# Hybrid transformer block: delta-rule scan, latent attention, layer norm and feed-forward

A Trainium2 kernel in Tile, and a series of changes to it. Each change is traced through the code, then its result is given.

The kernel runs one block over 1024 tokens of width 1024, with eight heads per branch, in phases that open and close stacks of SBUF and PSUM pools. Float32 operands are split by `split` into a high and a low F32R part, and most products add the three terms listed in `HL` in PSUM. `dn_unit` forms the decayed key-key and key-query blocks `an` for four 128-token chunks of a head and spills them to DRAM, and a GpSimd elimination over `nl` inverts the 64 by 64 blocks before the scan. `scores` and `values` compute causal softmax attention from `qn`, `kn` and `qr`, the softmax with query rows on partitions. No semaphore is written by hand in the printed code: Tile derives the waits from the tiles that each instruction reads and writes, and it holds back the first write of a reused slot until the earlier tile's accessors are done.

## The inputs

The reference program's inputs, by name, type and shape:

~~~text
x: float32 [1, 1024, 1024]
p: float32 [1, 1, 1024, 256]
positions: int32 [1, 1024]
w_in: float32 [1, 1024, 6864]
conv_w: float32 [1, 4, 3072]
dn_a_log: float32 [1, 8]
dn_dt_bias: float32 [1, 8]
dn_norm_w: float32 [1, 128]
q_norm_w: float32 [1, 384]
w_uq: float32 [1, 384, 8, 192]
kv_norm_w: float32 [1, 256]
w_uk: float32 [1, 256, 8, 128]
w_uv: float32 [1, 256, 8, 128]
w_br_dn: float32 [1, 1024, 1024]
w_br_mla: float32 [1, 1024, 1024]
w_o: float32 [1, 1024, 1024]
ln1_g: float32 [1, 1024]
ln1_b: float32 [1, 1024]
w_ffn_in: float32 [1, 1024, 5632]
w_ffn_out: float32 [1, 2816, 1024]
w_ple: float32 [1, 256, 1024]
w_ple_gate: float32 [1, 1024, 1024]
ln2_g: float32 [1, 1024]
ln2_b: float32 [1, 1024]
~~~

## The kernel

This version passes the check below. Parts that the changes do not touch are left out, as marked.

~~~python
from contextlib import ExitStack
import concourse.bass as bass
import concourse.tile as tile
from concourse import mybir
from concourse._compat import with_exitstack
F32 = mybir.dt.float32
F32R = mybir.dt.float32r
BF16 = mybir.dt.bfloat16
I32 = mybir.dt.int32
AF = mybir.ActivationFunctionType
ALU = mybir.AluOpType
AX = mybir.AxisListType
PSUM = bass.MemoryType.PSUM
DRAM = bass.MemoryType.DRAM
P = 128
S = 1024
D = 1024
NT = S // P
KT = D // P
H = 8
CQ = 384
CKV = 256
RD = 64
HID = 2816
NHID = HID // P
ALPHA = 2.0 ** 0.25
SCALE = 192.0 ** -0.5
MAGIC = 12582912.0
TWO_PI_PARTS = (6.28125, 0.00193500518798828125, 3.019915981956752e-07)
@with_exitstack
def tile_hybrid_block(ctx: ExitStack, tc: tile.TileContext, A: dict):
    nc = tc.nc
    def pool(stack, name, **kw):
        return stack.enter_context(tc.tile_pool(name=name, bufs=1, reuse_waits="tile", **kw))
    def split(src, hi, lo):
        nc.scalar.copy(hi, src)
        nc.vector.tensor_tensor(lo, src, hi.bitcast(F32), ALU.subtract)
    dram = pool(ctx, "dram", space=DRAM)
    qe_d = dram.tile([H, P, NT, P], F32, name="qe_d")
    ke_d = dram.tile([H, P, NT, P], F32, name="ke_d")
    ktok_d = dram.tile([H, P, NT, P], F32, name="ktok_d")
    vp_d = dram.tile([H, P, NT, P], F32, name="vp_d")
    an_d = dram.tile([H, P, NT, 2, P], F32, name="an_d")
    n_d = dram.tile([P, 64, 64], F32, name="n_d")
    u_d = dram.tile([P, 64, 64], F32, name="u_d")
    v11_d = dram.tile([64, 64, 64], F32, name="v11_d")
    z_d = dram.tile([H, P, S], F32, name="z_d")
    gdn_d = dram.tile([KT, P, S], F32, name="gdn_d")
    gml_d = dram.tile([KT, P, S], F32, name="gml_d")
    om_d = [dram.tile([H, P, 512], F32, name=f"om_d{i}") for i in range(2)]
    pw_d = dram.tile([NT, P, D], F32, name="pw_d")
    acc_d = dram.tile([NT, P, D], F32, name="acc_d")
    HH = NHID // 2
    xf_d = {n: [dram.tile([P, 512], F32, name=f"xf_d{n}_{k}") for k in range(HH)] for n in range(1, 8)}
    ym_d = [dram.tile([KT, P, 512], F32, name=f"ym_d{i}") for i in range(2)]
    qr_d = dram.tile([H, P, S], F32R, name="qr_d")
    qkv_d = [[dram.tile([P, S], F32, name=f"{n}_d{h}") for h in range(H)] for n in ("dq", "dk", "dv")]
    lat_d = {n: [dram.tile([P, k, S], F32R, name=f"{n}_d{i}") for i in range(2)] for n, k in (("cq", 3), ("ckv", 2), ("kr", 1))}
    const = pool(ctx, "const")
    masks = const.tile([P, 4, P], F32, name="masks")
    nc.sync.dma_start(out=masks, in_=A["masks"])
    ident, m_gt, m_le, m_neg = (masks[:, i] for i in range(4))
    m_gt_r = const.tile([P, P], F32R, name="m_gt_r")
    nc.scalar.copy(m_gt_r, m_gt)
    ident_b = const.tile([P, P], BF16, name="ident_b")
    nc.vector.tensor_copy(ident_b, ident)
    neg_b = const.tile([P, P], BF16, name="neg_b")
    nc.vector.tensor_copy(neg_b, m_neg)
    ones = const.tile([P, P], F32, name="ones")
    nc.vector.memset(ones, 1.0)
    ones_r = const.tile([P, P], F32R, name="ones_r")
    nc.scalar.copy(ones_r, ones)
    half = const.tile([P, 64], F32, name="half")
    nc.vector.memset(half, 0.5)
    nhalf = const.tile([P, 64], F32, name="nhalf")
    nc.vector.memset(nhalf, -0.5)
    cw = const.tile([P, 24, 4], F32, name="cw")
    nc.scalar.dma_start(out=cw, in_=A["conv_w"])
    dnw = const.tile([P, 1], F32, name="dnw")
    nc.scalar.dma_start(out=dnw, in_=A["dn_norm_w"])
    ssq = const.tile([P, H, NT], F32, name="ssq")
    ssk = const.tile([P, H, NT], F32, name="ssk")
    sk = const.tile([P, H, NT], F32, name="sk")
    ck = const.tile([P, H, NT], F32, name="ck")
    beta = const.tile([P, NT, H], F32, name="beta")
    eg = const.tile([P, NT, H], F32, name="eg")
    egd = const.tile([P, NT, H], F32, name="egd")
    egl = const.tile([P, NT, H], F32, name="egl")
    g_hl = const.tile([P, 2, NT, H], F32R, name="g_hl")
    xs = ExitStack()
    xp = pool(xs, "xp", side="right")
    xT = [[[xp.tile([P, 512], F32R, name=f"xT{i}_{k}_{n}") for n in range(2)] for k in range(KT)] for i in range(2)]
    wp_s = ExitStack()
    wpool = pool(wp_s, "wmain", side="right")
    lat = ExitStack()
    latp = pool(lat, "lat", side="right")
    cqT = [latp.tile([P, 3, S], F32R, name=f"cqT{i}") for i in range(2)]
    ckvT = [latp.tile([P, 2, S], F32R, name=f"ckvT{i}") for i in range(2)]
    krT = [latp.tile([P, S], F32R, name=f"krT{i}") for i in range(2)]
    ps1 = ExitStack()
    psf = pool(ps1, "psf", space=PSUM, side="right")
    psb_s = ExitStack()
    psb = pool(psb_s, "psb", space=PSUM)
    def bank(i):
        return psb.tile([P, 512], F32, name="ABCD"[i], bufs=1)
    def s_tile(tag="s"):
        return psf.tile([P, 512], F32, name=tag, bufs=2)
    HL = ((0, 0), (0, 1), (1, 0))
    def half_w(i):
        return wpool.tile([P, 4, P], F32R, name=f"w{i}", bufs=4)
    def load_w(src):
        st = wpool.tile([P, KT, P], F32, name="wst", bufs=2)
        nc.sync.dma_start(out=st, in_=src)
        w = []
        for q in range(2):
            w.append([half_w(i) for i in range(2)])
            split(st[:, q * 4:q * 4 + 4], *w[q])
        return w
    def gate_out(m):
        return (AF.Silu if m < 8 else AF.Sigmoid), (z_d, gdn_d, gml_d)[m // 8][m % 8]
    def gate_tile(m, w=None):
# ... lines 122 to 128 left out
        zo = wpool.tile([P, S], F32, name="zo", bufs=2)
# ... lines 130 to 133 left out
    NF = 3
# ... lines 135 to 140 left out
    for k in range(KT):
        fst = []
        for m in range(NF if k % 2 == 0 else 0):
            st = pw1.tile([P, CQ], F32, name="cn", bufs=3)[:, 0:256].rearrange("p (k a) -> p k a", k=2)
            nc.scalar.dma_start(out=st, in_=A["w_main"][24 + m][:, k:k + 2])
            fst.append(st)
        xst = wpool.tile([P, S], F32, name="zo" if k % 2 == 0 else "wst", bufs=2)
# ... lines 148 to 161 left out
    def lat_w(off, wd):
        out = []
        for k in range(KT):
            wst = pw1.tile([P, 384], F32, name="wst", bufs=3)
            nc.sync.dma_start(out=wst[:, 0:wd], in_=A["w_lat"][:, k, off:off + wd])
            hl = [pw1.tile([P, 384], F32R, name=f"wA{i}", bufs=8) for i in range(2)]
            split(wst[:, 0:wd], hl[0][:, 0:wd], hl[1][:, 0:wd])
            out.append(hl)
        return out
    wA = lat_w(0, 336)
    for m in (2, 0, 1):
        zo = wpool.tile([P, S], F32, name="zo", bufs=2)
        for n in range(2):
            ns = slice(n * 512, (n + 1) * 512)
            nc.scalar.activation(zo[:, ns], fps[m][n], AF.Silu)
        nc.scalar.dma_start(out=z_d[m], in_=zo)
    wn = pp.tile([P, CQ + CKV], F32, name="wn")
    nc.scalar.dma_start(out=wn[:, 0:CQ], in_=A["q_norm_w"].partition_broadcast(P))
    nc.scalar.dma_start(out=wn[:, CQ:], in_=A["kv_norm_w"].partition_broadcast(P))
    alog = pp.tile([P, 2, H], F32, name="alog")
    nc.scalar.dma_start(out=alog[:, 0], in_=A["dn_a_log"].partition_broadcast(P))
    nc.scalar.dma_start(out=alog[:, 1], in_=A["dn_dt_bias"].partition_broadcast(P))
    invf = pp.tile([P, 32], F32, name="invf")
    nc.scalar.dma_start(out=invf, in_=A["inv_freq"].partition_broadcast(P))
    posi = pp.tile([P, NT], I32, name="posi")
    nc.scalar.dma_start(out=posi, in_=A["positions"])
    posf = pp.tile([P, NT], F32, name="posf")
    nc.vector.tensor_copy(posf, posi)
    ang = pp.tile([P, NT, 32], F32, name="ang")
    nc.vector.tensor_tensor(ang, posf.unsqueeze(2).broadcast_to([P, NT, 32]),
                            invf.unsqueeze(1).broadcast_to([P, NT, 32]), ALU.mult)
    inv2pi = 0.15915494309189535
    kk = pp.tile([P, NT, 32], F32, name="kk")
# ... lines 195 to 199 left out
    trig = pp.tile([P, 2, NT, 32], F32, name="trig")
    cos, sin = trig[:, 0], trig[:, 1]
    lim = 3.1415925
    wrap = pp.tile([P, NT, 32], F32, name="wrap")
    nc.vector.tensor_scalar(wrap, ang, 1.5707963267948966, None, op0=ALU.is_gt)
    cang = pp.tile([P, 2, NT, 32], F32, name="cang")
# ... lines 206 to 209 left out
    trigq = pp.tile([P, 2, NT, 32], F32, name="trigq")
    nc.vector.tensor_scalar(trigq, trig, SCALE, None, op0=ALU.mult)
    kr_raw = pp.tile([P, NT, RD], F32, name="kr_raw")
    ba = pp.tile([P, NT, 16], F32, name="ba")
    for off, wd, c0, n, dst in ((0, 336, CQ, 2, ckvT), (336, 384, 0, 3, cqT)):
# ... lines 215 to 217 left out
        for t in range(NT):
# ... lines 219 to 227 left out
            ms = pp.tile([P, 1], F32, name="ms", bufs=3)
            cn = pw1.tile([P, CQ], F32, name="cn", bufs=3)[:, 0:nl_]
            nc.scalar.activation(cn, ps[:, 0:nl_], AF.Square, accum_out=ms)
            rs = pp.tile([P, 1], F32, name="rs", bufs=3)
# ... lines 232 to 239 left out
    def rope(out1, out2, t1, t2, c, s, tmp):
        nc.vector.tensor_tensor(out1, t1, c, ALU.mult)
        nc.vector.tensor_tensor(tmp, t2, s, ALU.mult)
        nc.vector.tensor_tensor(out1, out1, tmp, ALU.subtract)
        nc.vector.tensor_tensor(out2, t2, c, ALU.mult)
        nc.vector.tensor_tensor(tmp, t1, s, ALU.mult)
        nc.vector.tensor_tensor(out2, out2, tmp, ALU.add)
    kr2 = pp.tile([P, NT, 2, RD], F32, name="kr2")
    rtmp = pp.tile([P, NT, 32], F32, name="rtmp")
# ... lines 249 to 257 left out
    e1 = pp.tile([P, NT, H], F32, name="e1")
# ... lines 259 to 261 left out
    xa = pp.tile([P, NT, H], F32, name="xa")
    nc.vector.tensor_tensor(xa, ba[:, :, 8:16], alog[:, 1].unsqueeze(1).broadcast_to([P, NT, H]), ALU.add)
    na = pp.tile([P, NT, H], F32, name="na")
    nc.vector.scalar_tensor_tensor(na, xa, -1.0, xa, op0=ALU.mult, op1=ALU.min)
    y = pp.tile([P, NT, H], F32, name="y")
    nc.scalar.activation(y, na, AF.Exp)
    den = pp.tile([P, NT, H], F32, name="den")
    nc.vector.tensor_scalar(den, y, 2.0, None, op0=ALU.add)
    nc.vector.reciprocal(den, den)
    sa = pp.tile([P, NT, H], F32, name="sa")
    nc.vector.tensor_tensor(sa, y, den, ALU.mult)
    s2 = pp.tile([P, NT, H], F32, name="s2")
    nc.vector.tensor_tensor(s2, sa, sa, ALU.mult)
    acc = pp.tile([P, NT, H], F32, name="acc")
# ... lines 276 to 281 left out
    nea = pp.tile([P, H], F32, name="nea")
    nc.scalar.activation(nea, alog[:, 0], AF.Exp)
    g = pp.tile([P, NT, H], F32, name="g")
# ... lines 285 to 291 left out
    gcs = pp.tile([P, NT, H], F32, name="gcs")
# ... lines 293 to 300 left out
    wq = [pb.tile([P, 3, 512], F32R, name=f"wq{i}") for i in range(2)]
    for k in range(3):
        st = wpool.tile([P, 512], F32, name="wst", bufs=2)
        nc.sync.dma_start(out=st, in_=A["w_uq_rope"][:, k])
        split(st, wq[0][:, k], wq[1][:, k])
    SPILL = {2: [("kr", krT, 0), ("kr", krT, 1)], 3: [("cq", cqT, 0)], 4: [("cq", cqT, 1)]}
    for t in range(NT):
# ... lines 308 to 313 left out
        with tc.high_priority():
# ... lines 315 to 322 left out
            qro = pb.tile([P, H, RD], F32, name="qro", bufs=2)
            qtmp = pb.tile([P, H, 32], F32, name="qtmp", bufs=1)
# ... lines 325 to 327 left out
            stk = pb.tile([P, H, 2, RD], F32R, name="stk", bufs=2)
            split(qro, stk[:, :, 0], stk[:, :, 1])
            qt = pb.tile([P, H, P], F32R, name="qt", bufs=2)
# ... lines 331 to 345 left out
    def r_tile(tag, shape, dt=F32):
        return rp_.tile(shape, dt, name=tag, bufs=1)
    def g_tile(nm):
        return g2.tile([P, 512], F32, name=nm, bufs=1)
    xq = {(r, c): [[xT[i][r * 4 + k][c] for k in range(4)] for i in range(2)] for r in range(2) for c in range(2)}
    for nm in ("T1", "T2", "T3"):
        xq[nm] = [[tp0.tile([P, 512], F32R, name=f"{nm}{i}{k}") for k in range(4)] for i in range(2)]
# ... lines 353 to 355 left out
    for k in range(4):
# ... lines 357 to 365 left out
        nc.vector.tensor_tensor(tf[1], x22, tf[0], ALU.subtract)
        nc.gpsimd.tensor_tensor(tf[2], x22, x12, ALU.subtract)
        nc.gpsimd.tensor_tensor(t4[k], tf[1], x21, ALU.subtract)
        for nm, v in zip(("T2", "T1", "T3"), (tf[1], tf[0], tf[2])):
            split(v, *[xq[nm][i][k] for i in range(2)])
    gate_tile(7)
    for k in range(4):
        hl = [xp.tile([P, 512], F32R, name=f"xT{i}_{k}_1") for i in range(2)]
        split(t4[k], *hl)
        for i in range(2):
            xq["T4"][i].append(hl[i])
    def quarter(src, neg=False):
        hl = [half_w(i) for i in range(2)]
        if neg:
            nc.scalar.mul(hl[0], src, -1.0)
            nc.vector.scalar_tensor_tensor(hl[1], src, -1.0, hl[0].bitcast(F32), op0=ALU.mult, op1=ALU.subtract)
        else:
            split(src, hl[0], hl[1])
        return hl
    def wsum(nm, x, y, op):
        v = g_tile(nm).rearrange("p (k a) -> p k a", k=4)
        nc.gpsimd.tensor_tensor(v, x, y, op)
        return v
    npair, nbank = [0], [0]
    def pair(ma, mb, done, first=False, last=False):
# ... lines 391 to 393 left out
        for r, m in enumerate((ma, mb)):
            st = wpool.tile([P, KT, P], F32, name="wst", bufs=2) if par == 0 else \
                g2.tile([P, S], F32, name=f"raw{r}", bufs=1).rearrange("p (k a) -> p k a", k=KT)
            nc.sync.dma_start(out=st, in_=A["w_main"][m])
            raw += [st[:, 0:4], st[:, 4:8]]
            pre.append(r_tile(f"c{2 + r}", [P, S]) if last else wpool.tile([P, S], F32, name="zo", bufs=2) if par == 0 else g2.tile([P, S], F32, name=f"pre{r}", bufs=1))
# ... lines 400 to 403 left out
        def prod(w, key):
            bk = bank(nbank[0] % 4)
            nbank[0] += 1
            x = xq[key]
            for k in range(4):
                for j, (a, b) in enumerate(HL):
                    nc.tensor.matmul(bk, w[a][:, k], x[b][k], start=(k == 0 and j == 0), stop=(k == 3 and j == 2))
            return bk
        def add(out, x, y):
            nc.vector.tensor_tensor(out, x, y, ALU.add)
        w1, w2, w4 = (lambda: quarter(a11)), (lambda: quarter(a12)), (lambda: quarter(a22, True))
        w3, w7 = (lambda: quarter(wsum("S3", a12, s2, ALU.subtract))), (lambda: quarter(wsum("S3", a11, a21, ALU.subtract)))
        def seventh():
            p7 = prod(w7(), "T3")
            add(c22, p7, c22 if first else c12)
            add(c21, p7, c21)
        if first:
# ... lines 421 to 426 left out
            seventh()
        elif last:
            nc.scalar.copy(c21, prod(quarter(s2), "T2"))
            add(c12, prod(quarter(s1), "T1"), c21)
# ... lines 431 to 447 left out
    def conv(u, m, v):
        acc = r_tile("c3", [P, S])
        nc.scalar.activation(acc, v, AF.Copy, scale=cw[:, m, 3:4])
        for d in (1, 2, 3):
            nc.vector.scalar_tensor_tensor(acc[:, d:], v[:, 0:S - d], cw[:, m, 3 - d:4 - d], acc[:, d:], op0=ALU.mult, op1=ALU.add)
        nc.scalar.activation(acc, acc, AF.Silu)
        nc.sync.dma_start(out=qkv_d[m // H][m % H], in_=acc)
    def gate(u, m, v):
        fn, dst = gate_out(m - 24)
        nc.scalar.activation(v, v, fn)
        nc.sync.dma_start(out=dst, in_=v)
    def dn_unit(h, hf):
        t0, ns = hf * 4, slice(hf * 512, (hf + 1) * 512)
        us4 = slice(t0, t0 + 4)
        kq = r_tile("c0", [P, 2, 512]) if hf == 0 else g2.tile([P, 2, 512], F32, name="kq", bufs=1)
        nc.sync.dma_start(out=kq[:, 0], in_=qkv_d[1][h][:, ns])
# ... lines 464 to 467 left out
        for which in (0, 1):
# ... lines 469 to 471 left out
            if which == 0:
                nc.scalar.copy(ktok, tp)
                sq = r_tile("e3", [P, 4, P])
                nc.scalar.activation(sq, tp, AF.Square)
                nc.vector.tensor_reduce(ssk[:, h, us4], sq, axis=AX.X, op=ALU.add)
            else:
                sq = r_tile("e3", [P, 4, P])
                for t in range(4):
                    nc.scalar.activation(sq[:, t], tp[:, t], AF.Square, accum_out=ssq[:, h, t0 + t:t0 + t + 1])
        nc.sync.dma_start(out=ktok_d[h, :, us4], in_=ktok)
        nc.vector.tensor_scalar(ssk[:, h, us4], ssk[:, h, us4], 1e-6, None, op0=ALU.add)
        nc.gpsimd.tensor_tensor(sk[:, h, us4], ssk[:, h, us4], half[:, 0:4], ALU.pow)
        nc.vector.reciprocal(ck[:, h, us4], ssk[:, h, us4])
        nc.vector.tensor_tensor(ck[:, h, us4], ck[:, h, us4], beta[:, us4, h], ALU.mult)
        tp = s_tile("t").rearrange("p (t a) -> p t a", t=4)
        for t in range(4):
            nc.tensor.transpose(tp[:, t], vT[:, t * P:(t + 1) * P], ident)
        nc.vector.tensor_tensor(vp, tp, sk[:, h, us4].unsqueeze(2).broadcast_to([P, 4, P]), ALU.mult)
        nc.sync.dma_start(out=vp_d[h, :, us4], in_=vp)
        gm = r_tile("c2", [P, 2, 4, P], F32R)
        for i in range(2):
            nc.gpsimd.tensor_tensor(gm[:, i], m_le.unsqueeze(1).broadcast_to([P, 4, P]),
                                    g_hl[:, i, us4, h].bitcast(F32).unsqueeze(2).broadcast_to([P, 4, P]), ALU.mult)
        dps = s_tile().rearrange("p (t a) -> p t a", t=4)
        for i in range(2):
            nc.tensor.matmul(dps, m_gt_r, gm[:, i], start=i == 0, stop=i == 1)
        dm = r_tile("e4", [P, 4, P])
        nc.scalar.activation(dm, dps, AF.Exp)
        eps_ = s_tile().rearrange("p (t a) -> p t a", t=4)
        for i in range(2):
            nc.tensor.matmul(eps_, ones_r, gm[:, i], start=i == 0, stop=i == 1)
        er = r_tile("e5", [P, 4, P])
        nc.scalar.activation(er, eps_, AF.Exp)
        for t in range(4):
            nc.vector.scalar_tensor_tensor(dm[:, t], dm[:, t], ck[:, h, t0 + t:t0 + t + 1], m_le, op0=ALU.mult, op1=ALU.mult)
        ke = r_tile("e6", [P, 4, P])
        for dst, which, spill in ((ke, 0, ke_d), (er, 1, qe_d)):
            nc.gpsimd.tensor_tensor(dst, er, kq[:, which].rearrange("p (t a) -> p t a", t=4), ALU.mult)
            nc.sync.dma_start(out=spill[h, :, us4], in_=dst)
        an = r_tile("c1", [P, 4, 2, P])
        for u in range(2):
            gp = s_tile().rearrange("p (t b a) -> p t b a", t=2, b=2)
            for t in range(2):
                c0 = slice((u * 2 + t) * P, (u * 2 + t + 1) * P)
                nc.tensor.matmul(gp[:, t], kq[:, 0, c0], kq[:, :, c0], start=t == 0, stop=t == 1)
            us = slice(u * 2, u * 2 + 2)
            nc.vector.tensor_tensor(an[:, us], gp, dm[:, us].unsqueeze(2).broadcast_to([P, 2, 2, P]), ALU.mult)
        nc.sync.dma_start(out=an_d[h, :, us4], in_=an)
        for b in range(2):
            bs = slice(b * 64, b * 64 + 64)
            l0 = b * 64 + h * 8 + t0
            nc.sync.dma_start(out=n_d[l0:l0 + 4].rearrange("t j i -> j t i"), in_=an[bs, :, 0, bs])
    gates = [(24 + m, 24 + m + 1) for m in range(NG0, 24, 2)]
    dn_units = []
    NGB, UPP = (1, 1, 2, 4), 2
# ... lines 527 to 531 left out
    for n, o in enumerate(order):
        if n == 0:
            with tc.issue_after(p1b_end.ins):
                pair(*o[:3], True)
        else:
            pair(*o[:3], n < 2, n == len(order) - 1)
        for _ in range(UPP):
            if dn_units:
                dn_unit(*dn_units.pop(0))
        if len(o) > 3:
            dn_units += [(o[3] + u // 2, u % 2) for u in range(4)]
    latp = pool(rest, "lat2")
    ckvT = [latp.tile([P, 2, S], F32R, name=f"ckvT{i}") for i in range(2)]
    cqT = [latp.tile([P, 3, S], F32R, name=f"cqT{i}") for i in range(2)]
    krT = [latp.tile([P, S], F32R, name=f"krT{i}") for i in range(2)]
    for nm, v in (("ckv", ckvT), ("cq", cqT), ("kr", krT)):
        for i in range(2):
            nc.gpsimd.dma_start(out=v[i].unsqueeze(1) if nm == "kr" else v[i], in_=lat_d[nm][i])
    g2_s.close()
    wp_s.close()
    xs.close()
    psb_s.close()
    p3 = ExitStack()
    ip = pool(p3, "inv", side="right")
    p4 = ExitStack()
    bp4 = pool(p4, "attnB", side="right")
    pp4 = pool(p4, "ple0", side="right")
    ap = pool(p4, "attnA", side="right")
    def wsplit(src, st, w):
        nc.sync.dma_start(out=st, in_=src)
        split(st, w[0], w[1])
        return w
    vals, st_q = {}, {}
    def p_tile():
        return psa.tile([P, 512], F32, name="p", bufs=1)
    def proj_v(h, pst):
        if h % 2 == 0:
            wv = wsplit(A["w_uv"][h // 2], r_tile("e6", [P, 2, 256]), [r_tile(f"e{2 + i}", [P, 2, 256], F32R) for i in range(2)])
            vv = [[ap.tile([P, 256], F32R, name=f"vv{i}", bufs=10) for i in range(2)] for _ in range(NT)]
            vals[h] = vals[h + 1] = vv
            for u in range(4):
                ps = pst().rearrange("p (t a) -> p t a", t=2)
                for tt in range(2):
                    t = u * 2 + tt
                    n = 0
                    for c in range(2):
                        for a, b in HL:
                            nc.tensor.matmul(ps[:, tt], ckvT[a][:, c, t * P:(t + 1) * P], wv[b][:, c],
                                             start=(tt == 0 and n == 0), stop=(tt == 1 and n == 5))
                            n += 1
                for tt in range(2):
                    split(ps[:, tt], vv[u * 2 + tt][0], vv[u * 2 + tt][1])
    def proj_qk(h, pst):
        wk_ = r_tile(f"e{h % 2}", [P, 2, 2, P], F32R)
        wkn = wsplit(A["w_uk"][h], r_tile("e6", [P, 2, P]), [wk_[:, i] for i in range(2)])
        wqn = wsplit(A["w_uq_nope"][h], r_tile("e6", [P, 3, P]),
                     [bp4.tile([P, 3, P], F32R, name=f"wqn{i}", bufs=1) if h % 2 else r_tile(f"e{4 + i}", [P, 3, P], F32R)
                      for i in range(2)])
        qn, kn, qr = [], [], []
        for n in range(2):
            ns = slice(n * 512, (n + 1) * 512)
            for w, nk, src, dst, nm in ((wkn, 2, ckvT, kn, "kn"), (wqn, 3, cqT, qn, "qn")):
                pv = pst()
# ... lines 595 to 597 left out
                if nm == "qn":
                    hl = [bp4.tile([P, 512], F32R, name=f"{nm}{i}", bufs=4) for i in range(2)]
# ... lines 600 to 606 left out
            q1 = bp4.tile([P, 512], F32R, name="qr", bufs=4)
            nc.gpsimd.dma_start(out=q1, in_=qr_d[h, :, ns])
            qr.append(q1)
        st_q[h] = (qn, kn, qr)
    def scores(h, gq):
        qn, kn, qr = st_q[h]
        pr = []
        for ii in range(4):
            i = gq * 4 + ii
            nk = (i + 1) * P
            ps = psc.tile([P, 1024], F32, name="f", bufs=2)
            qs = slice(ii * P, (ii + 1) * P)
            chunks = [(c, min(512, nk - c * 512)) for c in range(gq + 1)]
            ops = [(qn[gq][a], [kn[c][b] for c in range(gq + 1)]) for a, b in HL]
            ops += [(qr[gq], [krT[b][:, c * 512:(c + 1) * 512] for c in range(gq + 1)]) for b in range(2)]
            for n, (l, r) in enumerate(ops):
                for c, w in chunks:
                    nc.tensor.matmul(ps[:, c * 512:c * 512 + w], l[:, qs], r[c][:, 0:w], start=n == 0,
                                     stop=(n == 4 and c != gq))
            nc.tensor.matmul(ps[:, i * P:nk], ident_b, neg_b, start=False, stop=True)
            nm = ap.tile([P, 1], F32, name="nm", bufs=4)
            nc.vector.tensor_reduce(nm, ps[:, 0:nk], axis=AX.X, op=ALU.max, negate=True)
            pt = ap.tile([P, 512 * (gq + 1)], F32, name=f"pr{gq}", bufs=4)
            sm = ap.tile([P, 1], F32, name="sm", bufs=4)
            nc.scalar.activation(pt[:, 0:nk], ps[:, 0:nk], AF.Exp, bias=nm, accum_out=sm)
            rv = ap.tile([P, 1], F32, name="rv", bufs=4)
            nc.vector.reciprocal(rv, sm)
            nc.vector.tensor_scalar(pt[:, 0:nk], pt[:, 0:nk], rv, None, op0=ALU.mult)
            pr.append(pt)
        return pr
    def values(h, gq, pr):
        hh = h % 2
        vv = vals[h]
        po = psa.tile([P, 512], F32, name="o", bufs=1)
        last = gq * 4 + 3
        for kt in range(last + 1):
            i0 = max(kt - gq * 4, 0)
            w = 512 - i0 * P
            tp = psa.tile([P, 512], F32, name="t", bufs=2)
            for ii in range(i0, 4):
                nc.tensor.transpose(tp[:, (ii - i0) * P:(ii - i0 + 1) * P], pr[ii][:, kt * P:(kt + 1) * P], ident)
            hl = [ap.tile([P, 512], F32R, name=f"pt{i}", bufs=3) for i in range(2)]
            split(tp[:, 0:w], hl[0][:, 0:w], hl[1][:, 0:w])
            for j, (a, b) in enumerate(HL):
                nc.tensor.matmul(po[:, i0 * P:512], vv[kt][a][:, hh * P:(hh + 1) * P], hl[b][:, 0:w],
                                 start=(kt == 0 and j == 0), stop=(kt == last and j == 2))
        oo = ap.tile([P, 512], F32, name="oo", bufs=1)
        nc.scalar.copy(oo, po)
# ... lines 655 to 658 left out
    ps1 = ExitStack()
    psa = pool(ps1, "psa", space=PSUM, side="right")
    psc = pool(ps1, "psc", space=PSUM)
    ple_w = {}
    def ple_proj(u):
        th, q, tt = u // 8, u // 2 % 4, u % 2
        if u % 8 == 0:
            pT = [pp4.tile([P, 2, 512], F32R, name=f"pT{i}", bufs=1) for i in range(2)]
            for k in range(2):
                st = pp4.tile([P, 512], F32, name="pst", bufs=1)
# ... lines 669 to 671 left out
        if tt == 0:
            st = pp4.tile([P, 2, 256], F32, name="pst", bufs=1)
            nc.sync.dma_start(out=st, in_=A["w_ple"][q])
            ple_w["w"] = [pp4.tile([P, 2, 256], F32R, name=f"wp{i}", bufs=1) for i in range(2)]
# ... lines 676 to 678 left out
        for t in range(2):
            ts = slice((tt * 2 + t) * P, (tt * 2 + t + 1) * P)
            for k in range(2):
                for j, (a, b) in enumerate(HL):
                    nc.tensor.matmul(ps[:, t], pT[a][:, k, ts], w[b][:, k], start=(t == 0 and k == 0 and j == 0),
                                     stop=(t == 1 and k == 1 and j == 2))
        po = pp4.tile([P, 2, 256], F32, name="po", bufs=1)
        nc.scalar.copy(po, ps)
        t0 = th * 4 + tt * 2
        nc.sync.dma_start(out=pw_d[t0:t0 + 2, :, q * 256:(q + 1) * 256].rearrange("t p c -> p t c"), in_=po)
    p0 = scores(0, 0)
    proj_qk(1, p_tile)
    nl = ip.tile([P, 64, 64], F32, name="nl")
    nc.sync.dma_start(out=nl, in_=n_d)
    for k in range(62, 0, -1):
        w = 63 - k
        r = max(1, 512 // w)
        for k0 in range(0, k, r):
            kn_ = min(k, k0 + r)
            tmp = ip.tile([P, 512], F32, name="itmp", bufs=2)
            tv = tmp[:, 0:(kn_ - k0) * w].rearrange("p (a b) -> p a b", b=w)
            nc.gpsimd.tensor_tensor(tv, nl[:, k0:kn_, k:k + 1].broadcast_to([P, kn_ - k0, w]),
                                    nl[:, k:k + 1, k + 1:64].broadcast_to([P, kn_ - k0, w]), ALU.mult)
            nc.gpsimd.tensor_tensor(nl[:, k0:kn_, k + 1:64], nl[:, k0:kn_, k + 1:64], tv, ALU.subtract)
    nc.gpsimd.memset(nl.rearrange("p a b -> p (a b)")[:, 0:4096:65], -1.0)
    nc.sync.dma_start(out=u_d, in_=nl)
    for c in range(8):
        tmp = ip.tile([P, 512], F32, name="itmp", bufs=2)
        vl = tmp[0:64].rearrange("p (a b) -> p a b", a=8)
        nc.gpsimd.tensor_copy(vl, nl[0:64, :, c * 8:c * 8 + 8].rearrange("p a b -> p b a"))
        nc.gpsimd.dma_start(out=v11_d[:, c * 8:c * 8 + 8], in_=vl)
    PLE, ple_u = ((1,1),)*8, list(range(16))
    for h in range(H):
# ... lines 712 to 728 left out
    p5 = ExitStack()
    psq = pool(p5, "psq", space=PSUM, side="right")
    psy = pool(p5, "psy", space=PSUM)
    def s_tile(tag, bufs):
        return (psq if tag in "zo" else psy).tile([P, 512], F32, name=tag, bufs=bufs)
    odp_s = ExitStack()
    odp = pool(odp_s, "odp", side="right")
    od = [odp.tile([P, H, S], F32R, name=f"od{i}") for i in range(2)]
    yp = pool(p5, "ymla", side="right")
    sp = pool(p5, "scan")
    om = []
    def branch_unit(dn, n, m):
        ns = slice(n * 512, (n + 1) * 512)
        if m == 0 and not dn:
            om.clear()
            for h in range(H):
                so = yp.tile([P, 512], F32, name="oms", bufs=2)
                nc.sync.dma_start(out=so, in_=om_d[n][h])
                hl = [yp.tile([P, 512], F32R, name=f"om{i}", bufs=8) for i in range(2)]
                split(so, hl[0], hl[1])
                om.append(hl)
        st = yp.tile([P, KT, P], F32, name="wst", bufs=1)
        nc.sync.dma_start(out=st, in_=A["w_br_dn" if dn else "w_br_mla"][m])
        w = [yp.tile([P, KT, P], F32R, name=f"w{i}", bufs=2) for i in range(2)]
        split(st, w[0], w[1])
        gm = yp.tile([P, 512], F32, name="gm", bufs=2)
        nc.sync.dma_start(out=gm, in_=(gdn_d if dn else gml_d)[m, :, ns])
        if dn:
            ym = yp.tile([P, 512], F32, name="oms", bufs=2)
            nc.sync.dma_start(out=ym, in_=ym_d[n][m])
        ps = s_tile("y", 2)
        for k in range(KT):
            for j, (a, b) in enumerate(HL):
                nc.tensor.matmul(ps, w[a][:, k], od[b][:, k, ns] if dn else om[k][b], start=(k == 0 and j == 0),
                                 stop=(k == KT - 1 and j == 2))
        nc.vector.tensor_tensor(gm, ps, gm, ALU.mult)
        if dn:
            nc.vector.tensor_tensor(gm, ym, gm, ALU.add)
        nc.sync.dma_start(out=ym_d[n][m], in_=gm)
    mla_units = [(0, n, m) for n in range(2) for m in range(KT)]
    NA = 1
    for u in mla_units[:NA]:
        branch_unit(*u)
    cd = odp.tile([P, H, NT], F32, name="cd")
    nc.vector.tensor_tensor(cd, ck, egd.rearrange("p t h -> p h t"), ALU.mult)
    qeps = odp.tile([P, H, NT], F32, name="qeps")
    nc.vector.tensor_scalar(qeps, ssq, 1e-6, 1.28e-4, op0=ALU.add, op1=ALU.mult)
    ubuf = [[sp.tile([P, 4, P], F32, name=f"ub{i}{j}") for j in range(2)] for i in range(2)]
# ... lines 777 to 781 left out
    def hb(a, t, h0):
        return a[:, h0:h0 + 4, t].unsqueeze(2).broadcast_to([P, 4, P])
    def tb(a, t, h0):
        return a[:, t, h0:h0 + 4].unsqueeze(2).broadcast_to([P, 4, P])
    def t4(nm, bufs, dt=F32):
        return sp.tile([P, 4, P], dt, name=nm, bufs=bufs)
    def s4(tag, bufs=1):
        return s_tile(tag, bufs).rearrange("p (h a) -> p h a", h=4)
    def scan_prep(t, gh):
# ... lines 791 to 793 left out
        U = ubuf[gh][t % 2]
        nc.sync.dma_start(out=U[0:64, :, 0:64], in_=ud_v[0, t, :, hs])
        nc.sync.dma_start(out=U[64:128, :, 64:128], in_=ud_v[1, t, :, hs])
        n12 = sp.tile([64, 2, 4, 64], F32, name="n12", bufs=2)
# ... lines 798 to 805 left out
        rt = sp.tile([P, 4, 64], F32, name="rt", bufs=2)
# ... lines 807 to 813 left out
    def scan_step(t, gh, U, ke, kt, vp, qe, at, zt):
# ... lines 815 to 828 left out
        if t < NT - 1:
# ... lines 830 to 834 left out
            S1 = sp.tile([P, 4, P], F32, name=f"S{gh}", bufs=2)
# ... lines 836 to 849 left out
        ms = sp.tile([P, 4], F32, name="ms", bufs=2)
        sq = sp.tile([P, P], F32, name="sq", bufs=1)
# ... lines 852 to 854 left out
        rs = sp.tile([P, 4], F32, name="rs", bufs=2)
# ... lines 856 to 879 left out
    def f_tile():
        return psb.tile([P, 1024], F32, name="f", bufs=2)
    def s_tile(tag="s"):
        return psf.tile([P, 512], F32, name=tag, bufs=2)
    accp = pool(ctx, "accp")
    def acc_tile(dt=F32):
        return accp.tile([P, D], dt, name="acc", bufs=8)
# ... lines 887 to 889 left out
    mT = [{q: mp.tile([P, 4, 512], F32R, name=f"m{i}_{q[0]}{q[1]}") for q in quads} for i in range(2)]
    woA_s = ExitStack()
    woA = pool(woA_s, "woA")
    def half_row():
        return woA.tile([P, 512], F32, name="wos", bufs=3)
    def wo_rows(pl, k):
        w = [pl.tile([P, D], F32R, name=f"wo{i}", bufs=4) for i in range(2)]
        for n in range(2):
            ns = slice(n * 512, (n + 1) * 512)
            st = half_row()
            nc.sync.dma_start(out=st, in_=A["w_o"][:, k, ns])
            split(st, w[0][:, ns], w[1][:, ns])
        return w
# ... lines 903 to 931 left out
    def ln_consts(g, b):
        gt = lnp.tile([P, D], F32, name="lng", bufs=1)
        nc.scalar.dma_start(out=gt, in_=A[g].partition_broadcast(P))
        bt = lnp.tile([P, D], F32, name="lnb", bufs=1)
        nc.scalar.dma_start(out=bt, in_=A[b].partition_broadcast(P))
        return gt, bt
    def layer_norm(v, ps, al, gt, bt):
        sm = lnp.tile([P, 2], F32, name="sm", bufs=3)
        nc.vector.scalar_tensor_tensor(v, v, al, ps, op0=ALU.mult, op1=ALU.add, accum_out=sm[:, 0:1])
        nc.vector.tensor_scalar(sm[:, 0:1], sm[:, 0:1], -1.0 / D, None, op0=ALU.mult)
        norm_rows(v, sm, gt, bt)
    def norm_rows(v, sm, gt, bt):
        jk = lnp.tile([P, D], F32, name="jk", bufs=1)
        nc.scalar.activation(jk, v, AF.Square, bias=sm[:, 0:1], accum_out=sm[:, 1:2])
        rs = lnp.tile([P, 1], F32, name="lrs", bufs=3)
        nc.vector.tensor_scalar(sm[:, 1:2], sm[:, 1:2], 1.0 / D, 1e-5, op0=ALU.mult, op1=ALU.add)
        nc.gpsimd.tensor_tensor(rs, sm[:, 1:2], nhalf[:, 0:1], ALU.pow)
        nc.vector.scalar_tensor_tensor(v, v, sm[:, 0:1], gt, op0=ALU.add, op1=ALU.mult)
        nc.vector.scalar_tensor_tensor(v, v, rs, bt, op0=ALU.mult, op1=ALU.add)
# ... lines 951 to 957 left out
    def ring(src, tile_of, staging):
        out = []
        for k in range(KT):
            st = staging.tile([P, 256], F32, name="rst", bufs=2)
            nc.sync.dma_start(out=st, in_=src[:, k])
            hl = [tile_of(i, k) for i in range(2)]
            split(st, hl[0], hl[1])
            out.append(hl)
        return out
    def out_proj(ps, t, kh):
        for k in range(kh * 4, kh * 4 + 4):
            for j, (a, b) in enumerate(HL):
                for n in range(2):
                    ns = slice(n * 512, (n + 1) * 512)
                    nc.tensor.matmul(ps[:, ns], mT[a][kh, t // 4][:, k % 4, t % 4 * P:(t % 4 + 1) * P], wo[k][b][:, ns],
                                     start=(k == 0 and j == 0), stop=(k == KT - 1 and j == 2))
    wg0 = None
    for t in range(NT):
# ... lines 976 to 994 left out
        if t == 3:
            wg0 = ring(A["w_ple_gate"][0], lambda i, k: rp.tile([P, 256], F32R, name=f"r{i}", bufs=8), rp)
# ... lines 997 to 1001 left out
    def sub_split(key, parts, hl):
        for k in range(4):
            tf = pl.tile([P, 512], F32, name="tf", bufs=2)
            nc.vector.tensor_tensor(tf, parts[0][1][:, k].bitcast(F32), parts[1][1][:, k].bitcast(F32),
                                    ALU.add if parts[1][0] > 0 else ALU.subtract)
            for sg_, ap_ in parts[2:]:
                nc.vector.tensor_tensor(tf, tf, ap_[:, k].bitcast(F32), ALU.add if sg_ > 0 else ALU.subtract)
            split(tf, hl[0][:, k], hl[1][:, k])
        sums[key] = hl
    def b_(r, c):
        return mT[0][r, c], mT[1][r, c]
    def t_tiles(nm):
        return [tsp.tile([P, 4, 512], F32R, name=f"{nm}{i}") for i in range(2)]
# ... lines 1015 to 1019 left out
    def w_tile(i):
        return fw.tile([P, 4, P], F32R, name=f"w{i}", bufs=5)
    def ring_tile(q):
        tiles = {}
        def tile_of(i, k):
            if q % 2:
                return pl.tile([P, 256], F32R, name=f"r{i}", bufs=8)
            if k % 2 == 0:
                tiles[i] = w_tile(i).rearrange("p (u b) a -> p u (b a)", u=2)
            return tiles[i][:, k % 2]
        return tile_of
    for q in range(4):
# ... lines 1032 to 1034 left out
        for u in range(2):
            pv = pl.tile([P, 4, 256], F32, name="pw", bufs=2)
            nc.sync.dma_start(out=pv, in_=pw_d[u * 4:u * 4 + 4, :, cs].rearrange("t p c -> p t c"))
            pw.append(pv)
        for t in range(NT):
# ... lines 1040 to 1045 left out
            sg = pl.tile([P, 256], F32, name="sg", bufs=2)
# ... lines 1047 to 1065 left out
    sub_split("T4", ((1, t2[0]), (-1, b21[0]), (1, t2[1]), (-1, b21[1])),
              [mp.tile([P, 4, 512], F32R, name=f"m{i}_01") for i in range(2)])
# ... lines 1068 to 1070 left out
    fp = pool(p8, "ffnin")
    def quarter(src, neg=False):
        hl = [w_tile(i) for i in range(2)]
        if neg:
            nc.scalar.mul(hl[0], src, -1.0)
            nc.vector.scalar_tensor_tensor(hl[1], src, -1.0, hl[0].bitcast(F32), op0=ALU.mult, op1=ALU.subtract)
        else:
            split(src, hl[0], hl[1])
        return hl
    def product(bank, w, x):
        for k in range(4):
            for j, (a, b) in enumerate(HL):
                nc.tensor.matmul(bank, w[a][:, k], x[b][:, k], start=(k == 0 and j == 0), stop=(k == 3 and j == 2))
    def bank(nm, bufs=1):
        return (pswh if nm[0] in "ABC" else pswl).tile([P, 512], F32, name=nm, bufs=bufs)
    def wsum(nm, x, y):
        v = (fw if nm in ("S1", "S2") else fp).tile([P, 4, P], F32, name=nm, bufs=1)
        nc.vector.tensor_tensor(v, x, y, ALU.add if nm == "S1" else ALU.subtract)
        return v
    def half_tile(nm, bufs=1):
        return fp.tile([P, 512], F32, name=nm, bufs=bufs)
    def pair(j, last):
# ... lines 1093 to 1100 left out
        act = fp.tile([P, S], F32, name="act", bufs=2)
# ... lines 1102 to 1106 left out
        def prod(n, nm):
            bk = bank(nm)
            product(bk, operands[n][0](), operands[n][1])
            return bk
        def add(out, x, y):
            nc.vector.tensor_tensor(out, x, y, ALU.add)
# ... lines 1113 to 1160 left out
        def put(n, v):
            nc.sync.dma_start(out=xf_d[n][k], in_=v)
        def form(n, x, y):
            v = fp.tile([P, 512], F32, name=f"T{n}", bufs=1)
            nc.gpsimd.tensor_tensor(v, x, y, ALU.subtract)
            put(n, v)
            return v
# ... lines 1168 to 1179 left out
    XB, WB = 2, 3
    def load_rows(q):
        pl_ = fo[0] if q == (0, 0) else fo[1]
        wr[q] = []
        for k in range(HH):
            v = pl_.tile([P, 512], F32, name=f"a{q[0]}{q[1]}_{k}", bufs=1)
            nc.sync.dma_start(out=v, in_=A["w_ffn_out"][q[1] * HH + k][:, q[0] * 512:(q[0] + 1) * 512])
            wr[q].append(v)
    def x_form(n, k):
        st = fo[0].tile([P, 512], F32, name="xs", bufs=4)
        nc.sync.dma_start(out=st, in_=xf_d[n][k])
        if n == 4:
            hl = [fo[i].tile([P, 512], F32R, name=f"a{i}0_{k}", bufs=1) for i in range(2)]
        else:
            hl = [fo[0].tile([P, 512], F32R, name=f"xh{i}", bufs=XB) for i in range(2)]
        split(st, *hl)
        return hl
    def w_form(n, k):
        a11, a12, a21, a22 = (wr[q][k] if q in wr else None for q in ((0, 0), (0, 1), (1, 0), (1, 1)))
        if n == 4:
            hl = [fo[1].tile([P, 512], F32R, name=f"a01_{k}" if i == 0 else f"wl_{k}", bufs=1) for i in range(2)]
# ... lines 1201 to 1203 left out
        if n == 7:
            v = fo[1].tile([P, 512], F32, name="s3", bufs=2)
# ... lines 1206 to 1217 left out
        hl = [fo[0].tile([P, 512], F32R, name=f"wh{i}", bufs=WB) for i in range(2)]
        split(v, *hl)
        return hl
    def open_down():
        fo[0] = pool(p9, "fo0", side="right")
        load_rows((0, 0))
        for k in range(2):
            ready[k] = x_form(1, k), w_form(1, k)
# ... lines 1226 to 1235 left out
    def down_mm(bk, t, x, w, k):
        for j, (a, b) in enumerate(HL):
            nc.tensor.matmul(bk, x[a][:, t * P:(t + 1) * P], w[b], start=(k == 0 and j == 0), stop=(k == HH - 1 and j == 2))
    def half_sum(t, cs):
        sums_lo[t] = lnp.tile([P, 2], F32, name="sm", bufs=8)
        jk = lnp.tile([P, D], F32, name="jk", bufs=1)
        nc.scalar.activation(jk[:, cs], acc[t][:, cs], AF.Copy, accum_out=sums_lo[t][:, 0:1])
    def finish(t, cs, ps):
        v, sm = acc[t], sums_lo[t]
        nc.vector.scalar_tensor_tensor(v[:, cs], v[:, cs], 1.0, ps, op0=ALU.mult, op1=ALU.add, accum_out=sm[:, 1:2])
        nc.vector.tensor_scalar(sm[:, 0:1], sm[:, 0:1], sm[:, 1:2], -1.0 / D, op0=ALU.add, op1=ALU.mult)
        norm_rows(v, sm, *ln2)
        nc.sync.dma_start(out=A["out"][t], in_=v)
    for i, n in enumerate((1, 2, 7, 5, 6, 3, 4)):
        bk = [psd[i % 2].tile([P, 512], F32, name="f", bufs=4) for _ in range(4)]
# ... lines 1251 to 1267 left out
        for t in range(4):
# ... lines 1269 to 1275 left out
            if n == 1:
                xt.append(fo[1].tile([P, 512], F32, name=f"x{t}"))
# ... lines 1278 to 1291 left out
    def a(name):
        return np.asarray(inputs[name])
    def tiles(m):
        return m.reshape(m.shape[0] // P, P, m.shape[1] // P, P).transpose(2, 1, 0, 3)
    def rows(m):
        return m.reshape(m.shape[0] // P, P, m.shape[1]).transpose(1, 0, 2)
    def quarters(m):
        return m.reshape(m.shape[0] // P, P, 4, 256).transpose(2, 1, 0, 3)
# ... lines 1300 to 1331 left out
def kernel(**inputs):
# ... lines 1333 to 1337 left out
    for name, a in _layouts(inputs).items():
        arrays[f"in_{name}_dram"] = a
        aps[name] = nc.dram_tensor(f"in_{name}_dram", a.shape, mybir.dt.from_np(a.dtype), kind="ExternalInput").ap()
    out = nc.dram_tensor("out_0_dram", (1, S, D), F32, kind="ExternalOutput").ap()
# ... lines 1342 to 1347 left out
~~~

## The check

Each version is built for the chip and then run in the instruction-level simulator with its race detector on. The run must end, and the outputs must be finite and agree with the reference within bounds. A version can fail by a data race (a PSUM bank conflict among them), a semaphore race, a deadlock, NaN or inf, wrong values, a read of memory that it has not written, or a refusal by the build. The simulator fills memory that was never written with NaN and refuses most reads of bytes that still belong to an earlier tile. Tile gives a tile its slot at its first write; tiles of one tag take their slots in the order in which the code first writes them, while other ready work may be reordered; a deadlock over slots is found when the kernel is built.

## Change 1, to the kernel above

~~~diff
--- before.py
+++ after.py
@@ -624,12 +624,11 @@
                     nc.tensor.matmul(ps[:, c * 512:c * 512 + w], l[:, qs], r[c][:, 0:w], start=n == 0,
                                      stop=(n == 4 and c != gq))
             nc.tensor.matmul(ps[:, i * P:nk], ident_b, neg_b, start=False, stop=True)
-            nm = ap.tile([P, 1], F32, name="nm", bufs=4)
+            row = ap.tile([P, 3], F32, name="row", bufs=4)
+            nm, sm, rv = (row[:, i:i + 1] for i in range(3))
             nc.vector.tensor_reduce(nm, ps[:, 0:nk], axis=AX.X, op=ALU.max, negate=True)
             pt = ap.tile([P, 512 * (gq + 1)], F32, name=f"pr{gq}", bufs=4)
-            sm = ap.tile([P, 1], F32, name="sm", bufs=4)
             nc.scalar.activation(pt[:, 0:nk], ps[:, 0:nk], AF.Exp, bias=nm, accum_out=sm)
-            rv = ap.tile([P, 1], F32, name="rv", bufs=4)
             nc.vector.reciprocal(rv, sm)
             nc.vector.tensor_scalar(pt[:, 0:nk], pt[:, 0:nk], rv, None, op0=ALU.mult)
             pr.append(pt)
~~~

The change replaces the three one-column tiles `nm`, `sm` and `rv` in `scores` with columns of one three-column tile, `row`, which keeps four buffers. Two things are to be checked: whether the `Exp` activation may read `nm` as its bias and write `sm` through `accum_out` in the same tile, and whether each `row` slot is reused only after the last read of `rv`.

Column 0 of `row` is written by `tensor_reduce`, column 1 by the `Exp` activation through `accum_out`, and column 2 by `reciprocal`. Each column is 4 bytes, so the activation reads bytes 0 to 3 of a partition and writes bytes 4 to 7, and the two never overlap. The four instructions form one chain: VectorE writes `nm`, ScalarE reads it and writes `sm`, VectorE reads `sm` and writes `rv`, and `tensor_scalar` reads `rv`. Even tracking the whole tile would add only edges that run the same way. The Trainium skill's VectorE page says a same-engine read-after-write needs a semaphore; Tile records that dependency on `rv`.

`scores` makes four `row` tiles per call and `bufs=4` gives four slots. The fifth tile is first written by a `tensor_reduce` of the next call. A tile's release depends on all its accessors, the last being the `tensor_scalar` that reads `rv`. That instruction needs its own `pt`, `sm` and `rv`, never a later `row`, so every wait points to earlier code and no circle closes.

Verdict: it passes the check.

Result: the version passed the check.

## Change 2, to the kernel above

~~~diff
--- before.py
+++ after.py
@@ -490,11 +490,12 @@
         nc.sync.dma_start(out=vp_d[h, :, us4], in_=vp)
         gm = r_tile("c2", [P, 2, 4, P], F32R)
         for i in range(2):
-            nc.gpsimd.tensor_tensor(gm[:, i], m_le.unsqueeze(1).broadcast_to([P, 4, P]),
-                                    g_hl[:, i, us4, h].bitcast(F32).unsqueeze(2).broadcast_to([P, 4, P]), ALU.mult)
+            for t in range(4):
+                nc.scalar.activation(gm[:, i, t], m_le, AF.Copy, scale=g_hl[:, i, t0 + t, h:h + 1].bitcast(F32))
         dps = s_tile().rearrange("p (t a) -> p t a", t=4)
         for i in range(2):
-            nc.tensor.matmul(dps, m_gt_r, gm[:, i], start=i == 0, stop=i == 1)
+            nc.tensor.matmul(dps, m_gt_r, gm[:, i], start=i == 0, stop=False)
+        nc.tensor.matmul(dps, neg_b, ident_b.unsqueeze(1).broadcast_to([P, 4, P]), start=False, stop=True)
         dm = r_tile("e4", [P, 4, P])
         nc.scalar.activation(dm, dps, AF.Exp)
         eps_ = s_tile().rearrange("p (t a) -> p t a", t=4)
@@ -502,8 +503,6 @@
             nc.tensor.matmul(eps_, ones_r, gm[:, i], start=i == 0, stop=i == 1)
         er = r_tile("e5", [P, 4, P])
         nc.scalar.activation(er, eps_, AF.Exp)
-        for t in range(4):
-            nc.vector.scalar_tensor_tensor(dm[:, t], dm[:, t], ck[:, h, t0 + t:t0 + t + 1], m_le, op0=ALU.mult, op1=ALU.mult)
         ke = r_tile("e6", [P, 4, P])
         for dst, which, spill in ((ke, 0, ke_d), (er, 1, qe_d)):
             nc.gpsimd.tensor_tensor(dst, er, kq[:, which].rearrange("p (t a) -> p t a", t=4), ALU.mult)
~~~

The change builds `gm` with ScalarE activations scaled by `g_hl`, adds a `neg_b` matmul to the `dps` group, and removes the multiply of `dm` by `ck` and `m_le`. Two things are to be checked: whether `neg_b` against `ident_b` makes `dm` zero exactly where `m_le` is zero, and whether `an` receives every factor, `ck` included, that its readers expect.

A matmul computes `lhsT.T @ rhs`, as the Trainium skill's TensorE page states. `scores` passes `ident_b, neg_b` and gets `neg_b` with queries on rows; here `neg_b, ident_b` gives its transpose, with keys on rows, which is the layout of `dps`. For a key after its query the sum selected by `m_gt_r` and `m_le` is empty, so `dps` holds only the penalty there and `Exp` gives 0, as it does in `scores`. The mask holds.

`gp` is `kq[:, 0, c0]` against `kq[:, :, c0]`, products of keys and queries that no printed line has normalised. `ck` is `beta` over the key's squared norm `ssk`, and the removed line was where it entered `dm`. Now `an` is `gp` times decay alone, and `n_d` receives it.

The elimination writes `nl[:, k0:kn_, k:k + 1]` times `nl[:, k:k + 1, k + 1:64]` into `itmp` and subtracts it, for `k` from 62 down to 1. Chained products now carry one undivided squared norm, a sum of 128 squares, per factor. At a squared norm of 10, for instance, 39 such norms multiply to 1e39, above float32's 3.4e38, and a chain here can have more than 39 factors, so `itmp` can become infinite.

Verdict: it produces NaN or inf.

Result: the version produced NaN or inf.

~~~text
NonfiniteError: itmp_6864 has 4 nonfinite elements, 0.006351626016260163%
~~~

## Change 3, on top of change 1

This one passes the check and is taken as given; a later change starts from it.

~~~diff
--- before.py
+++ after.py
@@ -26,12 +26,27 @@
 ALPHA = 2.0 ** 0.25
 SCALE = 192.0 ** -0.5
 MAGIC = 12582912.0
+LINE = 32
 TWO_PI_PARTS = (6.28125, 0.00193500518798828125, 3.019915981956752e-07)
 @with_exitstack
 def tile_hybrid_block(ctx: ExitStack, tc: tile.TileContext, A: dict):
     nc = tc.nc
+    class Lines:
+        def __init__(self, p):
+            self.p = p
+        def tile(self, shape, dt, name, **kw):
+            n = 1
+            for v in shape[1:]:
+                n *= v
+            if n % LINE:
+                last = n // shape[-1] if len(shape) > 2 else 1
+                full = -(-n // LINE) * LINE
+                assert full % last == 0
+                kw["padded_shape"] = [*shape[:-1], full // last]
+            return self.p.tile(shape, dt, name=name, **kw)
     def pool(stack, name, **kw):
-        return stack.enter_context(tc.tile_pool(name=name, bufs=1, reuse_waits="tile", **kw))
+        p = stack.enter_context(tc.tile_pool(name=name, bufs=1, reuse_waits="tile", **kw))
+        return p if "space" in kw else Lines(p)
     def split(src, hi, lo):
         nc.scalar.copy(hi, src)
         nc.vector.tensor_tensor(lo, src, hi.bitcast(F32), ALU.subtract)
~~~

## Change 4, on top of change 3

~~~diff
--- before.py
+++ after.py
@@ -91,7 +91,8 @@
     nc.vector.memset(nhalf, -0.5)
     cw = const.tile([P, 24, 4], F32, name="cw")
     nc.scalar.dma_start(out=cw, in_=A["conv_w"])
-    dnw = const.tile([P, 1], F32, name="dnw")
+    edge = ctx.enter_context(tc.tile_pool(name="edge", bufs=1, reuse_waits="tile", side="right"))
+    dnw = edge.tile([P, 1], F32, name="dnw", padded_shape=[P, 24])
     nc.scalar.dma_start(out=dnw, in_=A["dn_norm_w"])
     ssq = const.tile([P, H, NT], F32, name="ssq")
     ssk = const.tile([P, H, NT], F32, name="ssk")
~~~

The change takes `dnw` out of `const` and puts it in a new right-side pool, `edge`, opened directly through `tc.tile_pool` with a padded width of 24 elements. Two things are to be checked: whether every right-side tile placed after `edge` starts at an address that its instructions accept, and whether `edge` keeps `dnw` in place until its last read.

In the version it starts from, `Lines` pads `dnw` from 1 element to 32, so it takes 128 bytes per partition in `const`, on the left side. `edge` takes 24 elements, 96 bytes, on the right, and is opened before `xp`, the first other right-side SBUF pool. Left-side tiles behind `dnw` move by 128 bytes and right-side tiles by 96. The Trainium skill's SBUF page asks that an operand start at a multiple of its element size, 4 bytes for F32, F32R and I32 and 2 for BF16. Both shifts are multiples of 32, so every start stays legal. The two sides together use 32 bytes less, so pools that fitted still fit.

`edge` is entered on `ctx`, the stack that also holds `const`; the stacks closed midway, such as `xs` and `wp_s`, are separate. The name `edge` is new with this diff and makes one tile with `bufs=1`, so nothing takes its slot over. The tile keeps its shape `[P, 1]`, and readers are ordered behind the `nc.scalar.dma_start` that fills it.

Verdict: it passes the check.

Result: the version passed the check.

## Change 5, to the kernel above

~~~diff
--- before.py
+++ after.py
@@ -514,8 +514,10 @@
             for t in range(2):
                 c0 = slice((u * 2 + t) * P, (u * 2 + t + 1) * P)
                 nc.tensor.matmul(gp[:, t], kq[:, 0, c0], kq[:, :, c0], start=t == 0, stop=t == 1)
-            us = slice(u * 2, u * 2 + 2)
-            nc.vector.tensor_tensor(an[:, us], gp, dm[:, us].unsqueeze(2).broadcast_to([P, 2, 2, P]), ALU.mult)
+            for t in range(2):
+                tt = u * 2 + t
+                nc.vector.scalar_tensor_tensor(an[:, tt], gp[:, t], ck[:, h, t0 + tt:t0 + tt + 1],
+                                               dm[:, tt].unsqueeze(1).broadcast_to([P, 2, P]), op0=ALU.mult, op1=ALU.mult)
         nc.sync.dma_start(out=an_d[h, :, us4], in_=an)
         for b in range(2):
             bs = slice(b * 64, b * 64 + 64)
@@ -562,6 +564,8 @@
         split(st, w[0], w[1])
         return w
     vals, st_q = {}, {}
+    rvs_ = ap.tile([P, 2 * H * 4], F32, name="rvs", bufs=1)
+    rvs = [rvs_[:, i * H * 4:(i + 1) * H * 4] for i in range(2)]
     def p_tile():
         return psa.tile([P, 512], F32, name="p", bufs=1)
     def proj_v(h, pst):
~~~

The change replaces the `tensor_tensor` that forms `an` with one `scalar_tensor_tensor` per chunk, multiplying `gp` by `ck` and `dm`, and declares a tile `rvs_` with two slices in `rvs`. Two things are to be checked: whether `ap` can hold the declared `rvs_` without disturbing its other tiles, and whether each entry of `an` carries `ck` exactly once.

`rvs_` has its own tag, `rvs`, with 64 float32 columns, 256 bytes per partition. Its name and `rvs` are new with this diff, and no added line writes or reads them. Tile gives a slot at the first write, so `rvs_` takes none, and no tag of `ap` shares buffers with it. The first place does no harm.

`ck` is `beta` divided by `ssk`, the key's squared norm plus 1e-6. The diff leaves standing the earlier loop `nc.vector.scalar_tensor_tensor(dm[:, t], dm[:, t], ck[:, h, t0 + t:t0 + t + 1], m_le, op0=ALU.mult, op1=ALU.mult)`, so `dm` already holds decay times `ck` times mask. The new instruction forms `gp` times `ck` times `dm`. Every entry of `an`, key-key and key-query alike, therefore carries `ck` squared.

Both spills take the error along: `an_d` stores all of `an`, and `n_d` stores the key-key blocks that the elimination on `nl` turns into `u_d` and `v11_d`. The surplus factor differs from token to token and no printed line divides it out, so the delta-rule branch adds wrong numbers to `out`.

Verdict: it gives wrong values.

Result: the version gave wrong values.

~~~text
output 0 (1, 1024, 1024): relative error 5.488e-01 (under 2e-2 is asked for); farthest at (0, 265, 657): -6.991277694702148 for -24.661989212036133
~~~
